# A change to a kernel

A Trainium2 kernel in Tile for eight cores. Each change is traced through the code before it is run; then its result is given, and at the end why.

## The inputs

From the reference program:

~~~python
D_MODEL = 1024
BATCH = 1
SEQ = 1024
DEPTH = 1
PLE_DIM = 256
WIDTH_A = 1024
CONV_A = 3
WIDTH_B = 1024
CONV_B = 31
N_GROUPS = 4
EXPERTS_PER_GROUP = 8
N_EXPERTS = N_GROUPS * EXPERTS_PER_GROUP
TOP_K_IN_GROUP = 2
D_EXPERT = 512
ROW_BLOCK = 128
EPS = 1e-6
IN_COLS = 3 * WIDTH_A + 2 * WIDTH_B + 2 * D_MODEL
kernel_name = "hybrid_conv_conformer_hiermoe_ple"
_drawn_inputs = setup_float32
def setup_float32(seed: int = 0) -> dict:
    key = jax.random.key(0)
    ks = jax.random.split(key, 32)
    n = lambda k, shape, s: jax.random.normal(k, shape, jnp.float32) * s
    L, D = DEPTH, D_MODEL
    return {
        "x": n(ks[0], (BATCH, SEQ, D), 1.0),
        "p": n(ks[1], (DEPTH, BATCH, SEQ, PLE_DIM), 1.0),
        "mix_norm_g": 1.0 + n(ks[2], (L, D), 0.02),
        "w_in": n(ks[3], (L, D, IN_COLS), D ** -0.5),
        "conv_a_w": n(ks[4], (L, CONV_A, WIDTH_A), CONV_A ** -0.5),
        "w_out_a": n(ks[5], (L, WIDTH_A, D), WIDTH_A ** -0.5),
        "conv_b_w": n(ks[6], (L, CONV_B, WIDTH_B), CONV_B ** -0.5),
        "conv_b_b": n(ks[7], (L, WIDTH_B), 0.02),
        "ln_b_g": 1.0 + n(ks[8], (L, WIDTH_B), 0.02),
        "ln_b_b": n(ks[9], (L, WIDTH_B), 0.02),
        "w_out_b": n(ks[10], (L, WIDTH_B, D), WIDTH_B ** -0.5),
        "b_gate": n(ks[11], (L, 2 * D), 0.02),
        "w_o": n(ks[12], (L, D, D), D ** -0.5),
        "ffn_norm_g": 1.0 + n(ks[13], (L, D), 0.02),
        "w_router_group": n(ks[14], (L, D, N_GROUPS), D ** -0.5),
        "b_router_group": n(ks[15], (L, N_GROUPS), 0.01),
        "w_router_expert": n(ks[16], (L, D, N_EXPERTS), D ** -0.5),
        "b_router_expert": n(ks[17], (L, N_EXPERTS), 0.01),
        "w_exp_gate": n(ks[18], (L, N_EXPERTS, D, D_EXPERT), D ** -0.5),
        "w_exp_up": n(ks[19], (L, N_EXPERTS, D, D_EXPERT), D ** -0.5),
        "w_exp_down": n(ks[20], (L, N_EXPERTS, D_EXPERT, D), D_EXPERT ** -0.5),
        "ple_norm_g": 1.0 + n(ks[21], (L, D), 0.02),
        "w_ple_gate": n(ks[22], (L, D, D), D ** -0.5),
        "w_ple_proj": n(ks[23], (L, PLE_DIM, D), PLE_DIM ** -0.5),
        "final_norm_g": 1.0 + n(ks[24], (D,), 0.02),
    }
def setup_float32(seed=0):
    import zlib
    import numpy as np
    out = dict(_drawn_inputs(seed))
    spreads = {}
    factors = {'conv_b_b': 3.19,
     'ln_b_g': 4.443,
     'ln_b_b': 10.896,
     'b_gate': 4.237,
     'b_router_group': 64.0,
     'b_router_expert': 20.176,
     'ple_norm_g': 64.0,
     'final_norm_g': 8.122,
     'ffn_norm_g': 3.361}
    for name, (base, spread) in spreads.items():
        noise = np.random.default_rng([zlib.crc32(name.encode()), seed]).standard_normal(out[name].shape)
        drawn = base * np.exp(spread * noise) if base else spread * noise
        out[name] = __import__('jax').numpy.asarray(drawn.astype(out[name].dtype))
    for name, factor in factors.items():
        out[name] = (out[name] * factor).astype(out[name].dtype)
    return out
def setup_inputs():
    return {k: jnp.asarray(v).astype(jnp.bfloat16) for k, v in setup_float32(0).items()}
~~~

## The kernel

This version passes the check below. Lines that stand in the diff are not repeated here, as marked.

~~~python
import concourse.bass as bass
# ... lines 2 to 7 stand in the diff
ACTF = mybir.ActivationFunctionType
AX = mybir.AxisListType
GROUPS = [list(range(8))]
MESH8 = ("core_a", "core_b", "hbm")
def input_shard_spec():
    return {
        "p": (None, None, MESH8, None),
        "conv_a_w": (None, None, MESH8),
        "conv_b_w": (None, None, MESH8),
        "conv_b_b": (None, MESH8),
    }
def kernel(tc, ins, outs):
    nc = tc.nc
    out = outs[0]
    V, S, G, PE = nc.vector, nc.scalar, nc.gpsimd, nc.tensor
    pid = nc.partition_id()
    from contextlib import ExitStack
    es = ExitStack()
    with es:
        const = es.enter_context(tc.sbuf_pool(name="const", bufs=1))
        big = es.enter_context(tc.sbuf_pool(name="big", bufs=1))
        act = es.enter_context(tc.sbuf_pool(name="act", bufs=1))
        work = es.enter_context(tc.sbuf_pool(name="work", bufs=2))
        es2 = ExitStack()
        early = es2.enter_context(tc.sbuf_pool(name="early", bufs=1))
        ps = es.enter_context(tc.psum_pool(name="ps", bufs=3))
        psa = es.enter_context(tc.psum_pool(name="psa", bufs=1))
        dram = es.enter_context(tc.tile_pool(name="dram", bufs=1, space=bass.MemoryType.DRAM))
        x_d = ins["x"]
        idf = const.tile([128, 128], F32, name="idf")
        G.memset(idf[:], 0.0)
        G.affine_select(out=idf[:], in_=idf[:], compare_op=ALU.not_equal, fill=1.0, base=0,
                        pattern=[[-1, 128]], channel_multiplier=1)
        idb = const.tile([128, 128], BF, name="idb")
        V.tensor_copy(out=idb[:], in_=idf[:])
        onesf = const.tile([128, 128], F32, name="onesf")
# ... lines 44 to 49 stand in the diff
        nc.scalar.dma_start(out=prg[:], in_=ins["mix_norm_g"][0, :].rearrange("(k p) -> k p", p=128))
        xall = big.tile([128, 8, 1024], BF, name="xall", tag="S2")
        xt = [xall[:, b, :] for b in range(8)]
        win = big.tile([128, 7, 8, 128], BF, name="win", tag="S3")
        w_in = ins["w_in"]
        def load_x(b):
            nc.sync.dma_start(out=xt[b], in_=x_d[0, b * 128:(b + 1) * 128, :])
        def load_w(part):
            nc.sync.dma_start(
                out=win[:, part, :, :],
                in_=w_in[0, :, bass.ds(pid * 128 + part * 1024, 128)].rearrange("(k p) c -> p k c", p=128))
        for b in range(4):
            load_x(b)
        load_w(4)
# ... lines 64 to 70 stand in the diff
        prm = const.tile([32, 128], BF, name="prm")
        nc.vector.memset(prm[:], 0.0)
        nc.gpsimd.dma_start(out=prm[0:3, :], in_=ins["conv_a_w"][0, :, :])
        nc.gpsimd.dma_start(out=prm[3:4, :], in_=ins["conv_b_b"][:, :])
        nc.gpsimd.dma_start(out=prm[6:14, :], in_=ins["ln_b_g"][0, :].rearrange("(k p) -> k p", p=128))
        nc.gpsimd.dma_start(out=prm[14:22, :], in_=ins["ln_b_b"][0, :].rearrange("(k p) -> k p", p=128))
        nc.sync.dma_start(out=prm[4:5, :], in_=ins["b_gate"][:, bass.ds(pid * 128, 128)])
        nc.sync.dma_start(out=prm[5:6, :], in_=ins["b_gate"][:, bass.ds(pid * 128 + 1024, 128)])
        for part in (1, 2, 0, 5, 6):
            load_w(part)
        wbig = {}
        for n, tg_ in (("w_out_b", "S4"), ("w_out_a", "S5"), ("w_o", "S6")):
            wbig[n] = big.tile([128, 8, 1024], BF, name=n, tag=tg_)
            for q in range(2):
                nc.sync.dma_start(out=wbig[n][:, 4 * q:4 * q + 4, :], in_=ins[n][0, q * 512:(q + 1) * 512, :].rearrange("(k p) c -> p k c", p=128))
        wpp = act.tile([128, 2, 1024], BF, name="wpp")
        nc.sync.dma_start(out=wpp[:], in_=ins["w_ple_proj"][0, :, :].rearrange("(k p) c -> p k c", p=128))
        xown = act.tile([128, 1024], BF, name="xown")
        nc.sync.dma_start(out=xown[:], in_=x_d[0, bass.ds(pid * 128, 128), :])
        pown = act.tile([128, 256], BF, name="pown")
        nc.sync.dma_start(out=pown[:], in_=ins["p"][0, 0, :, :])
        wr = const.tile([128, 8, 36], BF, name="wr")
        nc.gpsimd.dma_start(out=wr[:, :, 0:4], in_=ins["w_router_group"][0, :, :].rearrange("(k p) c -> p k c", p=128))
        nc.gpsimd.dma_start(out=wr[:, :, 4:36], in_=ins["w_router_expert"][0, :, :].rearrange("(k p) c -> p k c", p=128))
# ... lines 95 to 100 stand in the diff
        nc.gpsimd.dma_start(out=gple[:], in_=ins["ple_norm_g"][0:1, :].broadcast_to((128, 1024)))
        gfin = const.tile([128, 1024], BF, name="gfin")
        nc.gpsimd.dma_start(out=gfin[:], in_=ins["final_norm_g"][:].unsqueeze(0).broadcast_to((128, 1024)))
        pq_ = ps.tile([128, 8], BF, name="pq_", tag="tp")
        PE.transpose(pq_[:], prg[:], idb[0:8, 0:8])
        gmix = const.tile([128, 8], F32, name="gmix")
        V.tensor_copy(out=gmix[:], in_=pq_[:])
        def rstd_of(ss, name, n=1):
            ms = work.tile([128, n], F32, name=name + "m", tag=f"ms{n}")
            V.tensor_scalar(out=ms[:], in0=ss, scalar1=1.0 / 1024, scalar2=1e-6, op0=ALU.mult, op1=ALU.add)
            r = work.tile([128, n], F32, name=name + "r", tag=f"rs{n}")
            G.tensor_tensor(out=r[:], in0=ms[:], in1=neghalf[:].broadcast_to((128, n)), op=ALU.pow)
            return r
        hhi = big.tile([128, 8, 1024], F16, name="hhi", tag="S0")
        hlo = big.tile([128, 8, 1024], F16, name="hlo", tag="S1")
        Rb = early.tile([128, 1024], F32, name="Rb")
        for hf in range(2):
            hs = slice(hf * 512, (hf + 1) * 512)
            for k in range(8):
                tp = ps.tile([128, 512], BF, name="tp", tag="tp")
                for b in range(4):
                    PE.transpose(tp[:, b * 128:(b + 1) * 128], xall[:, hf * 4 + b, k * 128:(k + 1) * 128], idb[:])
                S.activation(out=hhi[:, k, hs], in_=tp[:], func=ACTF.Copy, scale=gmix[:, k:k + 1])
                V.scalar_tensor_tensor(out=hlo[:, k, hs], in0=tp[:], scalar=gmix[:, k:k + 1],
                                       in1=hhi[:, k, hs], op0=ALU.mult, op1=ALU.subtract)
            ss = work.tile([128, 4], F32, name="ssx")
            for b in range(4):
                sq = work.tile([128, 1024], BF, name="sq", tag="w2k", bufs=5)
                if b % 2 == 0:
                    S.activation(out=sq[:], in_=xt[hf * 4 + b], func=ACTF.Square, accum_out=ss[:, b:b + 1])
                else:
                    V.scalar_tensor_tensor(out=sq[:], in0=xt[hf * 4 + b], scalar=1.0, in1=xt[hf * 4 + b],
                                           op0=ALU.mult, op1=ALU.mult, accum_out=ss[:, b:b + 1])
# ... lines 134 to 140 stand in the diff
        pp = ps.tile([128, 32], BF, name="pp", tag="tp")
        PE.transpose(pp[:], prm[:], idb[0:32, 0:32])
        par = const.tile([128, 32], F32, name="par")
        V.tensor_copy(out=par[:], in_=pp[:])
# ... lines 145 to 151 stand in the diff
            PE.transpose(pw[:, c, :], cro[:, c, :, :].rearrange("m j i -> m (j i)"), idb[0:8, 0:8])
        wst = const.tile([128, 4, 8], BF, name="wst")
        V.tensor_copy(out=wst[:], in_=pw[:])
        dmask = const.tile([128, 32], F32, name="dmask")
        V.tensor_reduce(out=dmask[:], in_=idf[:].rearrange("p (j i) -> p i j", i=32), axis=AX.X, op=ALU.add)
        ws = early.tile([128, 4, 8, 32], F16, name="ws")
        V.scalar_tensor_tensor(out=ws[:].rearrange("p c m i -> p (c m) i"),
                               in0=wst[:].rearrange("p c m -> p (c m)").unsqueeze(2).broadcast_to((128, 32, 32)), scalar=0.5,
                               in1=dmask[:].unsqueeze(1).broadcast_to((128, 32, 32)), op0=ALU.mult, op1=ALU.mult)
        UW = 1056
        u2 = early.tile([128, 2, UW + 4], F16, name="u2", tag="u2")
        V.memset(u2[:, :, 0:30], 0.0)
        V.memset(u2[:, :, 1054:UW + 4], 0.0)
        us_ = big.tile([128, 4, 2, UW], F16, name="us_", tag="S2")
        sendA = early.tile([128, 8, 128], F32, name="sendA", tag="sA")
        sendG = early.tile([128, 8, 2, 128], F32, name="sendG")
        sendB = early.tile([128, 8, 128], F32, name="sendB", tag="sB")
        s = early.tile([128, 1026], F32, name="s", tag="s")
        V.memset(s[:, 0:2], 0.0)
        def proj(part, h, tag="mm"):
            p_ = ps.tile([128, 512], F32, name=f"pj{part}", tag=tag, bufs=3)
            for k in range(8):
                PE.matmul(p_[:], win[:, part, k, :], hhi[:, k, h * 512:(h + 1) * 512], start=(k == 0), stop=False)
                PE.matmul(p_[:], win[:, part, k, :], hlo[:, k, h * 512:(h + 1) * 512], start=False, stop=(k == 7))
            return p_
        def scaled(p_, h, name):
            t = work.tile([128, 512], F32, name=name, tag="w2k", bufs=5)
            V.tensor_tensor(out=t[:], in0=p_[:], in1=Rb[:, h * 512:(h + 1) * 512], op=ALU.mult)
            return t
        for h in range(2):
            us = slice(30 + h * 512, 30 + (h + 1) * 512)
            th = scaled(proj(4, h), h, "th")
            S.activation(out=th[:], in_=th[:], func=ACTF.Tanh, scale=0.5)
            tv = scaled(proj(3, h), h, "tv")
            V.scalar_tensor_tensor(out=tv[:], in0=th[:], scalar=1.0, in1=tv[:], op0=ALU.add, op1=ALU.mult)
            S.activation(out=u2[:, 0, us], in_=tv[:], func=ACTF.Copy)
            V.tensor_tensor(out=u2[:, 1, us], in0=tv[:], in1=u2[:, 0, us], op=ALU.subtract)
        for c in range(4):
            for j in range(4):
                nc.sync.dma_start(out=us_[32 * j:32 * j + 32, c, :, :], in_=u2[32 * c:32 * c + 32, :, j:j + UW])
        for h in range(2):
            acs = scaled(proj(1, h), h, "acs")
            V.tensor_tensor(out=acs[:], in0=acs[:], in1=Rb[:, h * 512:(h + 1) * 512], op=ALU.mult)
            pax = proj(2, h)
            V.tensor_tensor(out=s[:, 2 + h * 512:2 + (h + 1) * 512], in0=acs[:], in1=pax[:], op=ALU.mult)
        for h in range(2):
            pc = ps.tile([128, 512], F32, name="pc", tag="mm", bufs=3)
            for m in range(8):
                for q in range(2):
                    for c in range(4):
                        o = h * 512 + 4 * m
                        PE.matmul(pc[32 * c:32 * c + 32, :], ws[:, c, m, :], us_[:, c, q, o:o + 512],
                                  start=(m == 0 and q == 0), stop=(m == 7 and q == 1))
            S.activation(out=sendB[:, 4 * h:4 * h + 4, :], in_=pc[:].rearrange("p (b t) -> p b t", t=128),
                         func=ACTF.Identity, bias=par[:, 3:4])
        def a2a(dst, src, pat):
            with tc.collective(replica_groups=GROUPS, shared_outs=[dst], sems=1) as cc:
                (rs,) = cc.sems
                inc = cc.remote_dma_broadcast_einops(dst, src, remote_sem=rs, rearrange=pat)
                cc.wait_inc(rs, 16, acquire=[dst])
        def allgather(dst, src, pat):
            with tc.collective(replica_groups=GROUPS, shared_outs=[dst], sems=1) as cc:
                (rs,) = cc.sems
                cc.remote_dma_broadcast_einops(dst, src, remote_sem=rs, repeat=pat)
                cc.wait_inc(rs, 16, acquire=[dst])
        recvA = early.tile([128, 8, 128], F32, name="recvA")
        recvG = early.tile([128, 8, 2, 128], F32, name="recvG")
        recvB = early.tile([128, 8, 128], F32, name="recvB")
        a2a(recvB[:], sendB[:], "R P S F -> S P R F")
        for h in range(2):
            c1 = work.tile([128, 512], F32, name="c1", tag="w2k", bufs=5)
            V.tensor_scalar(out=c1[:], in0=s[:, 2 + h * 512:2 + h * 512 + 512], scalar1=par[:, 2:3], scalar2=None, op0=ALU.mult)
            V.scalar_tensor_tensor(out=c1[:], in0=s[:, 1 + h * 512:1 + h * 512 + 512], scalar=par[:, 1:2], in1=c1[:],
                                   op0=ALU.mult, op1=ALU.add)
            V.scalar_tensor_tensor(out=c1[:], in0=s[:, h * 512:h * 512 + 512], scalar=par[:, 0:1], in1=c1[:],
                                   op0=ALU.mult, op1=ALU.add)
            tb = scaled(proj(0, h), h, "tb")
            V.tensor_tensor(out=sendA[:, 4 * h:4 * h + 4, :], in0=c1[:].rearrange("p (b t) -> p b t", t=128),
                            in1=tb[:].rearrange("p (b t) -> p b t", t=128), op=ALU.mult)
        a2a(recvA[:], sendA[:], "R P S F -> S P R F")
        for h in range(2):
            for j in range(2):
                tg = scaled(proj(5 + j, h), h, "tg")
# ... lines 235 to 240 stand in the diff
            S.activation(out=hi[:], in_=src, func=ACTF.Copy)
            V.tensor_tensor(out=lo[:], in0=src, in1=hi[:], op=ALU.subtract)
            return hi, lo
        def ymat(w, hi, lo, hb):
            py = ps.tile([128, 4, 128], F32, name="py", tag="mm", bufs=3)
            for db in range(4):
                for r in range(8):
                    wsl = wbig[w][:, r, (hb * 4 + db) * 128:(hb * 4 + db + 1) * 128]
                    PE.matmul(py[:, db, :], wsl, hi[:, r, :], start=(r == 0), stop=False)
                    PE.matmul(py[:, db, :], wsl, lo[:, r, :], start=False, stop=(r == 7))
            return py
        uh = early.tile([128, 8, 128], F16, name="ucth", tag="sph", bufs=2)
        S.activation(out=uh[:], in_=recvB[:], func=ACTF.Copy)
# ... lines 254 to 260 stand in the diff
        sqb = early.tile([128, 8, 128], F32, name="sqb", tag="sB")
        S.activation(out=sqb[:], in_=dd[:], func=ACTF.Square)
# ... lines 263 to 271 stand in the diff
        for r in range(8):
            S.activation(out=ubf[:, r, :], in_=dd[:, r, :], func=ACTF.Silu, scale=par[:, LNG + r:LNG + r + 1], bias=par[:, LNB + r:LNB + r + 1])
        uh, ul = split(ubf[:], "ub")
        yb = early.tile([128, 8, 128], F32, name="yb", tag="s")
        for hb in range(2):
            py = ymat("w_out_b", uh, ul, hb)
            S.activation(out=yb[:, hb * 4:hb * 4 + 4, :], in_=py[:], func=ACTF.Copy)
        sah, sal = split(recvA[:], "sa")
        mg = early.tile([128, 8, 128], F32, name="mg", tag="sA")
        for hb in range(2):
            hb4 = slice(hb * 4, hb * 4 + 4)
            V.scalar_tensor_tensor(out=yb[:, hb4, :], in0=recvG[:, hb4, 1, :], scalar=1.0, in1=yb[:, hb4, :], op0=ALU.add, op1=ALU.mult)
            py = ymat("w_out_a", sah, sal, hb)
            V.scalar_tensor_tensor(out=mg[:, hb4, :], in0=recvG[:, hb4, 0, :], scalar=1.0, in1=py[:], op0=ALU.add, op1=ALU.mult)
            V.tensor_tensor(out=mg[:, hb4, :], in0=mg[:, hb4, :], in1=yb[:, hb4, :], op=ALU.add)
        mh, ml = split(mg[:], "mg")
        x2 = act.tile([128, 1024], F32, name="x2")
        for h in range(2):
            po = ps.tile([128, 512], F32, name="po", tag="mm", bufs=3)
            for r in range(8):
                PE.matmul(po[:], mh[:, r, :], wbig["w_o"][:, r, h * 512:(h + 1) * 512], start=(r == 0), stop=False)
# ... lines 293 to 315 stand in the diff
            PE.matmul(pr[:], h2T[:, k, :], wrf[:, k, :], start=(k == 0), stop=(k == 7))
        lg = work.tile([128, 36], F32, name="lg")
        V.tensor_tensor(out=lg[:], in0=pr[:], in1=brb[:], op=ALU.add)
        gm = work.tile([128, 1], F32, name="gm")
        V.reduce_max(out=gm[:], in_=lg[:, 0:4], axis=AX.X)
        ngm = work.tile([128, 1], F32, name="ngm")
        V.tensor_scalar(out=ngm[:], in0=gm[:], scalar1=-1.0, scalar2=None, op0=ALU.mult)
        eg = work.tile([128, 4], F32, name="eg")
        gs = work.tile([128, 1], F32, name="gs")
        S.activation(out=eg[:], in_=lg[:, 0:4], func=ACTF.Exp, bias=ngm[:], accum_out=gs[:])
        pen = work.tile([128, 4], F32, name="pen")
        V.tensor_scalar(out=pen[:], in0=lg[:, 0:4], scalar1=gm[:], scalar2=-1e30, op0=ALU.is_lt, op1=ALU.mult)
        el = work.tile([128, 4, 8], F32, name="el")
        V.tensor_tensor(out=el[:], in0=lg[:, 4:36].rearrange("p (g e) -> p g e", e=8),
                        in1=pen[:].unsqueeze(2).broadcast_to((128, 4, 8)), op=ALU.add)
        elf = el[:].rearrange("p g e -> p (g e)")
        t8 = work.tile([128, 8], F32, name="t8")
        V.max(out=t8[:], in_=elf)
        nv1 = work.tile([128, 1], F32, name="nv1")
        V.tensor_scalar(out=nv1[:], in0=t8[:, 0:1], scalar1=-1.0, scalar2=None, op0=ALU.mult)
        ex = work.tile([128, 32], F32, name="ex")
        S.activation(out=ex[:], in_=elf, func=ACTF.Exp, bias=nv1[:])
        wm = work.tile([128, 32], F32, name="wm")
        den = work.tile([128, 1], F32, name="den")
        V.scalar_tensor_tensor(out=wm[:], in0=elf, scalar=t8[:, 1:2], in1=ex[:], op0=ALU.is_ge, op1=ALU.mult, accum_out=den[:])
        V.tensor_tensor(out=den[:], in0=den[:], in1=gs[:], op=ALU.mult)
        V.reciprocal(out=den[:], in_=den[:])
# ... lines 343 to 405 stand in the diff
            PE.transpose(tpp[:, k, :], pown[:, k * 128:(k + 1) * 128], idb[:])
        pT = act.tile([128, 2, 128], BF, name="pT")
        V.tensor_copy(out=pT[:], in_=tpp[:])
        for h in range(2):
            pq = ps.tile([128, 512], F32, name="pq", tag="mm")
            for k in range(2):
                PE.matmul(pq[:], pT[:, k, :], wpp[:, k, h * 512:(h + 1) * 512], start=(k == 0), stop=(k == 1))
            pg = ps.tile([128, 512], F32, name="pgg", tag="tp")
            for k in range(8):
                PE.matmul(pg[:], hpT[:, k, :], wbig["w_ple_gate"][:, k, h * 512:(h + 1) * 512], start=(k == 0), stop=(k == 7))
            tg = work.tile([128, 512], F32, name="tg", tag="w2k", bufs=5)
            S.activation(out=tg[:], in_=pg[:], func=ACTF.Tanh, scale=0.5)
            V.scalar_tensor_tensor(out=tg[:], in0=tg[:], scalar=1.0, in1=pq[:], op0=ALU.add, op1=ALU.mult)
# ... lines 419 to 427 stand in the diff
        nc.sync.dma_start(out=out[0, :, :].rearrange("(r p) f -> p r f", p=128), in_=oall[:])
~~~

## The check

Each version is built for the chip and then run in the instruction-level simulator with its race detector on. The run must end, and the outputs must be finite and agree with the reference within bounds. A version can fail by a data race, a semaphore race, a deadlock, NaN or inf, wrong values, a read of memory that it has not written, or a refusal by the build. The simulator fills memory that was never written with NaN and refuses most reads of bytes that still belong to an earlier tile. Tile gives a tile its slot at its first write; tiles of one tag take their slots in the order in which the code first writes them, while other ready work may be reordered; a deadlock over slots is found when the kernel is built. The race detector takes semaphore waits and drains, with what follows from them, as order. Queue order serves between TensorE's matmuls and transposes, except in the row-tile case below; on another engine it does not order a compute instruction's write after an earlier compute instruction's read, whatever the distance. It also counts as data races, when nothing orders them, two engines on one PSUM bank and 32-partition quadrant, reads included; two matmuls from different row tiles of one tiling mode into one bank and quadrant; and two Pool instructions in which different Q7 cores both read or both write the same 16 partitions, the cores being counted from each operand's start partition. A wait on an engine's compute instruction covers its earlier compute instructions. Most reads of SBUF or PSUM bytes last written under another tensor's name are refused, padding included.

## Change 1, to the kernel above

~~~diff
--- before.py
+++ after.py
@@ -2,6 +2,7 @@
 import concourse.tile as tile
 from concourse import mybir
 F32 = mybir.dt.float32
+I32 = mybir.dt.int32
 F16 = mybir.dt.float16
 BF = mybir.dt.bfloat16
 ALU = mybir.AluOpType
@@ -44,6 +45,20 @@
         V.memset(onesf[:], 1.0)
         onesh = const.tile([128, 128], F16, name="onesh")
         V.memset(onesh[:], 1.0)
+        onesb = const.tile([128, 128], BF, name="onesb")
+        V.memset(onesb[:], 1.0)
+        upb = const.tile([128, 128], BF, name="upb")
+        G.affine_select(out=upb[:], in_=onesb[:], compare_op=ALU.is_ge, fill=0.0, base=0,
+                        pattern=[[1, 128]], channel_multiplier=-1)
+        iot = const.tile([128, 512], F16, name="iot")
+        G.iota(iot[:], pattern=[[1, 512]], base=0, channel_multiplier=0, allow_small_or_imprecise_dtypes=True)
+        V.memset(iot[:, 511:512], -5000.0)
+        tok1 = const.tile([128, 8], F32, name="tok1")
+        G.iota(tok1[:], pattern=[[128, 8]], base=1, channel_multiplier=1, allow_small_or_imprecise_dtypes=True)
+        Hd = dram.tile([1024, 1024], BF, name="Hd")
+        Yd = dram.tile([1024, 1024], BF, name="Yd")
+        zt = work.tile([128, 1024], BF, name="zt", tag="w2k", bufs=5)
+        V.memset(zt[:], 0.0)
         neghalf = const.tile([128, 1], F32, name="neghalf")
         V.memset(neghalf[:], -0.5)
         prg = const.tile([8, 128], BF, name="prg")
@@ -64,7 +79,7 @@
         load_w(3)
         for b in range(4, 8):
             load_x(b)
-        crow = const.tile([8, 4, 128], BF, name="crow")
+        crow = early.tile([8, 4, 128], BF, name="crow")
         nc.vector.memset(crow[:], 0.0)
         nc.gpsimd.dma_start(out=crow[0:7, :, :], in_=ins["conv_b_w"][0, 0:28, :].rearrange("(m j) c -> m j c", j=4))
         nc.gpsimd.dma_start(out=crow[7:8, 0:3, :], in_=ins["conv_b_w"][0:1, 28:31, :])
@@ -95,6 +110,7 @@
         brb = const.tile([128, 36], BF, name="brb")
         nc.gpsimd.dma_start(out=brb[:, 0:4], in_=ins["b_router_group"][0:1, :].broadcast_to((128, 4)))
         nc.gpsimd.dma_start(out=brb[:, 4:36], in_=ins["b_router_expert"][0:1, :].broadcast_to((128, 32)))
+        nc.gpsimd.dma_start(out=Yd[:].rearrange("(b p) n -> p b n", p=128), in_=zt[:].unsqueeze(1).broadcast_to((128, 8, 1024)))
         gff = const.tile([128, 1024], BF, name="gff")
         nc.gpsimd.dma_start(out=gff[:], in_=ins["ffn_norm_g"][0:1, :].broadcast_to((128, 1024)))
         gple = const.tile([128, 1024], BF, name="gple")
@@ -134,7 +150,7 @@
             r = rstd_of(ss[:], "x", 4)
             pb = ps.tile([128, 512], F32, name="pb", tag="tp")
             for b in range(4):
-                dg = work.tile([128, 128], F32, name="dg")
+                dg = work.tile([128, 128], F32, name="dg", bufs=2)
                 V.tensor_scalar(out=dg[:], in0=idf[:], scalar1=r[:, b:b + 1], scalar2=None, op0=ALU.mult)
                 PE.matmul(pb[:, b * 128:(b + 1) * 128], onesf[:], dg[:], start=True, stop=True)
             S.activation(out=Rb[:, hs], in_=pb[:], func=ACTF.Copy)
@@ -145,7 +161,7 @@
         hbias = const.tile([128, 2], F32, name="hbias")
         V.tensor_scalar(out=hbias[:], in0=par[:, 4:6], scalar1=0.5, scalar2=None, op0=ALU.mult)
         LNG, LNB = 6, 14
-        cro = const.tile([8, 4, 4, 32], BF, name="cro")
+        cro = early.tile([8, 4, 4, 32], BF, name="cro")
         V.tensor_copy(out=cro[:], in_=crow[:].rearrange("m j (c i) -> m c j i", c=4))
         pw = ps.tile([128, 4, 8], BF, name="pw", tag="tp")
         for c in range(4):
@@ -235,6 +251,12 @@
                 S.activation(out=sendG[:, 4 * h:4 * h + 4, j, :], in_=tg[:].rearrange("p (b t) -> p b t", t=128),
                              func=ACTF.Tanh, scale=0.5, bias=hbias[:, j:j + 1])
         a2a(recvG[:].rearrange("p r i t -> p r (i t)"), sendG[:].rearrange("p r i t -> p r (i t)"), "R P S F -> S P R F")
+        wgu, wdn = [], []
+        for e in range(4):
+            wt = big.tile([128, 2, 8, 512], BF, name=f"wgu{e}", tag=f"S{(2, 3, 0, 1)[e]}")
+            for j, n in enumerate(("w_exp_gate", "w_exp_up")):
+                nc.sync.dma_start(out=wt[:, j], in_=ins[n][0, bass.ds(pid + 8 * e, 1), :, :].rearrange("o (k p) c -> p (o k) c", p=128))
+            wgu.append(wt)
         def split(src, nm):
             hi = early.tile([128, 8, 128], F16, name=nm + "h", tag="sph", bufs=2)
             lo = early.tile([128, 8, 128], F16, name=nm + "l", tag="spl", bufs=2)
@@ -254,7 +276,7 @@
         pm = psa.tile([128, 128], F32, name="pm", tag="ln")
         for r in range(8):
             PE.matmul(pm[:], onesh[:], uh[:, r, :], start=(r == 0), stop=(r == 7))
-        mu = work.tile([128, 128], F32, name="mu")
+        mu = work.tile([128, 128], F32, name="mu", bufs=1)
         V.tensor_scalar(out=mu[:], in0=pm[:], scalar1=1.0 / 1024, scalar2=None, op0=ALU.mult)
         dd = early.tile([128, 8, 128], F32, name="dd", tag="u2")
         V.tensor_tensor(out=dd[:], in0=recvB[:], in1=mu[:].unsqueeze(1).broadcast_to((128, 8, 128)), op=ALU.subtract)
@@ -263,9 +285,9 @@
         pv = psa.tile([128, 128], F32, name="pv", tag="ln")
         for r in range(8):
             PE.matmul(pv[:], onesf[:], sqb[:, r, :], start=(r == 0), stop=(r == 7))
-        var = work.tile([128, 128], F32, name="var")
+        var = work.tile([128, 128], F32, name="var", bufs=1)
         V.tensor_scalar(out=var[:], in0=pv[:], scalar1=1.0 / 1024, scalar2=1e-6, op0=ALU.mult, op1=ALU.add)
-        rsb = work.tile([128, 128], F32, name="rsb")
+        rsb = work.tile([128, 128], F32, name="rsb", bufs=1)
         G.tensor_tensor(out=rsb[:], in0=var[:], in1=neghalf[:].broadcast_to((128, 128)), op=ALU.pow)
         V.tensor_tensor(out=dd[:], in0=dd[:], in1=rsb[:].unsqueeze(1).broadcast_to((128, 8, 128)), op=ALU.mult)
         ubf = early.tile([128, 8, 128], F32, name="ubf", tag="sB")
@@ -293,23 +315,28 @@
                 PE.matmul(po[:], ml[:, r, :], wbig["w_o"][:, r, h * 512:(h + 1) * 512], start=False, stop=(r == 7))
             V.scalar_tensor_tensor(out=x2[:, h * 512:(h + 1) * 512], in0=po[:], scalar=0.5, in1=xown[:, h * 512:(h + 1) * 512],
                                    op0=ALU.mult, op1=ALU.add)
+        for q in range(2):
+            wt = big.tile([128, 2, 4, 1024], BF, name=f"wdn{q}", tag=f"S{4 + q}")
+            for j in range(2):
+                nc.sync.dma_start(out=wt[:, j], in_=ins["w_exp_down"][0, bass.ds(pid + 8 * (2 * q + j), 1), :, :].rearrange("o (k p) c -> p (o k) c", p=128))
+            wdn.append(wt)
         es2.close()
         late = es.enter_context(tc.sbuf_pool(name="late", bufs=1))
-        junk = late.tile([128, 1024], BF, name="junk", tag="E2")
+        junk = late.tile([128, 1024], BF, name="junk", tag="hE", bufs=2)
         ss2 = work.tile([128, 1], F32, name="ss2")
         S.activation(out=junk[:], in_=x2[:], func=ACTF.Square, accum_out=ss2[:])
         r2 = rstd_of(ss2[:], "f")
-        h2 = late.tile([128, 1024], F32, name="h2", tag="A4")
+        h2 = late.tile([128, 1024], F32, name="h2", tag="ah", bufs=2)
         V.scalar_tensor_tensor(out=h2[:], in0=x2[:], scalar=r2[:], in1=gff[:], op0=ALU.mult, op1=ALU.mult)
-        h2T = late.tile([128, 8, 128], F32, name="h2T", tag="B4")
-        h2Tb = late.tile([128, 8, 128], BF, name="h2Tb")
+        h2b = late.tile([128, 1024], BF, name="h2b", tag="oh")
+        S.activation(out=h2b[:], in_=h2[:], func=ACTF.Copy)
+        h2T = late.tile([128, 8, 128], F32, name="h2T", tag="ah", bufs=2)
         for hb in range(2):
             tq = ps.tile([128, 4, 128], F32, name="tq", tag="mm")
             for k in range(4):
                 PE.transpose(tq[:, k, :], h2[:, (hb * 4 + k) * 128:(hb * 4 + k + 1) * 128], idf[:])
             V.tensor_copy(out=h2T[:, hb * 4:hb * 4 + 4, :], in_=tq[:])
-            S.activation(out=h2Tb[:, hb * 4:hb * 4 + 4, :], in_=tq[:], func=ACTF.Copy)
-        wrf = const.tile([128, 8, 36], F32, name="wrf")
+        wrf = late.tile([128, 8, 36], F32, name="wrf")
         V.tensor_copy(out=wrf[:], in_=wr[:])
         pr = ps.tile([128, 36], F32, name="pr", tag="mm")
         for k in range(8):
@@ -343,63 +370,142 @@
         Gw = act.tile([128, 8, 4], F32, name="Gw")
         V.tensor_scalar(out=Gw[:].rearrange("p e g -> p g e"), in0=wm[:].rearrange("p (g e) -> p g e", e=8),
                         scalar1=den[:], scalar2=None, op0=ALU.mult)
-        h2all = big.tile([128, 8, 1024], BF, name="h2all", tag="S6")
         Gall = act.tile([128, 8, 4], F32, name="Gall")
-        allgather(h2all[:], h2Tb[:].rearrange("p k t -> p (k t)"), "R p f -> S p R f")
         a2a(Gall[:], Gw[:], "R P S F -> S P R F")
-        h2v = h2all[:].rearrange("p r (k t) -> p r k t", t=128)
-        part_d = dram.tile([1024, 1024], BF, name="part_d")
-        acc = [late.tile([128, 1024], F32, name=f"acc{b}") for b in range(4)]
-        for h in range(2):
-          for e in range(4):
-            wgu = big.tile([128, 2, 8, 512], BF, name="wgu", tag=f"S{e}")
-            wg, wu = wgu[:, 0], wgu[:, 1]
-            wd = big.tile([128, 4, 1024], BF, name="wd", tag=f"S{4+e%2}")
-            nc.sync.dma_start(out=wg, in_=ins["w_exp_gate"][0, bass.ds(pid + 8 * e, 1), :, :].rearrange("o (k p) c -> p (o k) c", p=128))
-            nc.sync.dma_start(out=wu, in_=ins["w_exp_up"][0, bass.ds(pid + 8 * e, 1), :, :].rearrange("o (k p) c -> p (o k) c", p=128))
-            nc.sync.dma_start(out=wd[:], in_=ins["w_exp_down"][0, bass.ds(pid + 8 * e, 1), :, :].rearrange("o (k p) c -> p (o k) c", p=128))
-            if True:
-                ahT = late.tile([128, 4, 512], BF, name="ahT", bufs=2)
+        allgather(Hd[:], h2b[:], "R p f -> S (R p) f")
+        Mgb = work.tile([128, 4, 8], BF, name="Mgb")
+        V.tensor_scalar(out=Mgb[:], in0=Gall[:].rearrange("p b g -> p g b"), scalar1=0.0, scalar2=None, op0=ALU.is_gt)
+        Mf = Mgb[:].rearrange("p g b -> p (g b)")
+        ptot = ps.tile([128, 32], F32, name="ptot", tag="tp")
+        PE.matmul(ptot[:], onesb[:], Mf, start=True, stop=True)
+        ppre = ps.tile([128, 32], F32, name="ppre", tag="tp")
+        PE.matmul(ppre[:], upb[:], Mf, start=True, stop=True)
+        tot = work.tile([128, 32], F32, name="tot")
+        V.tensor_copy(out=tot[:], in_=ptot[:])
+        incl = work.tile([128, 32], F32, name="incl")
+        V.tensor_tensor_scan(out=incl[:], data0=onesf[:, 0:32], data1=tot[:], initial=0.0, op0=ALU.mult, op1=ALU.add)
+        excl = work.tile([128, 32], F32, name="excl")
+        V.tensor_tensor(out=excl[:], in0=incl[:], in1=tot[:], op=ALU.subtract)
+        NCH = 3
+        ivf = work.tile([1, 2, NCH, 4], F32, name="ivf")
+        iv = act.tile([1, 2 * NCH * 4 + 1], I32, name="iv")
+        for c in range(NCH):
+            for w_, src in ((0, excl[0:1, 0:32:8]), (1, incl[0:1, 7:32:8])):
+                V.tensor_scalar(out=ivf[:, w_, c, :], in0=src, scalar1=-511.0 * c, scalar2=0.0, op0=ALU.add, op1=ALU.max)
+        V.tensor_scalar(out=ivf[:], in0=ivf[:], scalar1=511.0, scalar2=None, op0=ALU.min)
+        V.tensor_tensor(out=ivf[:, 1], in0=ivf[:, 1], in1=ivf[:, 0], op=ALU.subtract)
+        V.tensor_scalar(out=ivf[:, 1], in0=ivf[:, 1], scalar1=1.0, scalar2=None, op0=ALU.max)
+        V.tensor_copy(out=iv[:, 0:24], in_=ivf[:].rearrange("p w c g -> p (w c g)"))
+        V.tensor_copy(out=iv[:, 24:25], in_=incl[0:1, 31:32])
+        slot = work.tile([128, 8], F32, name="slot")
+        V.tensor_tensor(out=excl[:], in0=excl[:], in1=ppre[:], op=ALU.add)
+        V.tensor_tensor(out=excl[:], in0=excl[:], in1=Mf, op=ALU.mult)
+        V.tensor_reduce(out=slot[:], in_=excl[:].rearrange("p (g b) -> p b g", g=4), axis=AX.X, op=ALU.add)
+        V.tensor_scalar(out=slot[:], in0=slot[:], scalar1=-1.0, scalar2=None, op0=ALU.add)
+        gsum = work.tile([128, 8], F32, name="gsum")
+        V.tensor_reduce(out=gsum[:], in_=Gall[:], axis=AX.X, op=ALU.add)
+        vals = work.tile([128, 8, 4], F16, name="vals")
+        V.tensor_copy(out=vals[:, :, 0], in_=tok1[:])
+        V.tensor_copy(out=vals[:, :, 1], in_=gsum[:])
+        V.tensor_tensor(out=vals[:, :, 2], in0=gsum[:], in1=vals[:, :, 1], op=ALU.subtract)
+        ET = mybir.EngineType
+        hTs = late.tile([128, 8, 1024], BF, name="hTs")
+        V.memset(hTs[:, :, 512:1024], 0.0)
+        yTs = big.tile([128, 8, 1024], BF, name="yTs", tag="S6")
+        def chunk(c):
+            slc = slot
+            if c:
+                slc = work.tile([128, 8], F32, name="slc")
+                V.tensor_scalar(out=slc[:], in0=slot[:], scalar1=-511.0 * c, scalar2=None, op0=ALU.add)
+            oh = late.tile([128, 8, 512], F16, name="oh", tag="oh")
+            for b in range(8):
+                V.tensor_scalar(out=oh[:, b, :], in0=iot[:], scalar1=slc[:, b:b + 1], scalar2=None, op0=ALU.is_equal)
+            pi = ps.tile([128, 4, 4], F32, name="pi", tag="tp")
+            for i in range(4):
+                for b in range(8):
+                    PE.matmul(pi[:, i, 0:3], oh[:, b, i * 128:(i + 1) * 128], vals[:, b, 0:3], start=(b == 0), stop=(b == 7))
+            idxs = work.tile([128, 4], I32, name="idxs")
+            V.tensor_scalar(out=idxs[:], in0=pi[:, :, 0], scalar1=-1.0, scalar2=None, op0=ALU.add)
+            idxg = work.tile([128, 4], I32, name="idxg")
+            V.tensor_scalar(out=idxg[:], in0=pi[:, :, 0], scalar1=-1.0, scalar2=0.0, op0=ALU.add, op1=ALU.max)
+            wsl = work.tile([128, 4], F32, name="wsl")
+            V.tensor_copy(out=wsl[:], in_=pi[:, :, 1])
+            V.tensor_tensor(out=wsl[:], in0=wsl[:], in1=pi[:, :, 2], op=ALU.add)
+            _, vn = nc.values_load_multi_w_load_instructions(iv[0:1, 12 + 4 * c:16 + 4 * c], engines=[ET.PE, ET.Activation], min_val=1, max_val=511)
+            _, vb = nc.values_load_multi_w_load_instructions(iv[0:1, 4 * c:4 * c + 4], engines=[ET.DVE, ET.Activation], min_val=0, max_val=511)
+            for i in range(4):
+                rw = late.tile([128, 1024], BF, name="rw", tag="rw", bufs=4)
+                G.indirect_dma_start(out=rw[:], out_offset=None, in_=Hd[:, :],
+                                     in_offset=bass.IndirectOffsetOnAxis(ap=idxg[:, i:i + 1], axis=0))
+                tpx = ps.tile([128, 8, 128], BF, name="tpx", tag="tp")
+                for k in range(8):
+                    PE.transpose(tpx[:, k, :], rw[:, k * 128:(k + 1) * 128], idb[:])
+                if i % 2 == 0:
+                    V.tensor_copy(out=hTs[:, :, i * 128:(i + 1) * 128], in_=tpx[:])
+                else:
+                    S.activation(out=hTs[:, :, i * 128:(i + 1) * 128], in_=tpx[:], func=ACTF.Copy)
+            pes = [PE.shape_register(g) for g in range(4)]
+            acs_ = [S.shape_register(g) for g in range(4)]
+            for g in range(4):
+                PE.move_shape([pes[g]], [[(1, vn[g])]])
+                S.move_shape([acs_[g]], [[(1, vn[g])]])
+            for g in range(4):
+                hE = late.tile([128, 8, 512], BF, name="hE", tag="hE", bufs=2)
+                V.tensor_copy(out=hE[:], in_=hTs[:, :, bass.ds(vb[g], 512)])
+                ah = late.tile([128, 4, 512], BF, name="ah", tag="ah", bufs=2)
                 for ft in range(4):
                     pg = ps.tile([128, 512], F32, name="pg", tag="mm")
                     for k in range(8):
-                        PE.matmul(pg[:], wg[:, k, ft * 128:(ft + 1) * 128], h2v[:, 4 * h:4 * h + 4, k, :], start=(k == 0), stop=(k == 7))
+                        PE.matmul(pg[:].shape_from_register(pes[g]), wgu[g][:, 0, k, ft * 128:(ft + 1) * 128],
+                                  hE[:, k, :].shape_from_register(pes[g]), start=(k == 0), stop=(k == 7))
                     sg = work.tile([128, 512], F32, name="sg", tag="w2k", bufs=5)
-                    S.activation(out=sg[:], in_=pg[:], func=ACTF.Silu)
-                    pu = ps.tile([128, 512], F32, name="pu", tag="tp")
+                    S.activation(out=sg[:].shape_from_register(acs_[g]), in_=pg[:].shape_from_register(acs_[g]), func=ACTF.Silu)
+                    pu = ps.tile([128, 512], F32, name="pu", tag="mm")
                     for k in range(8):
-                        PE.matmul(pu[:], wu[:, k, ft * 128:(ft + 1) * 128], h2v[:, 4 * h:4 * h + 4, k, :], start=(k == 0), stop=(k == 7))
-                    V.tensor_tensor(out=ahT[:, ft, :], in0=sg[:], in1=pu[:], op=ALU.mult)
-                for tb in range(4):
-                    b = h * 4 + tb
-                    for dh in range(2):
-                        pd = ps.tile([128, 512], F32, name="pd", tag="mm")
-                        for ft in range(4):
-                            PE.matmul(pd[:], ahT[:, ft, tb * 128:(tb + 1) * 128], wd[:, ft, dh * 512:(dh + 1) * 512], start=(ft == 0), stop=(ft == 3))
-                        if e == 0:
-                            V.tensor_scalar(out=acc[b % 4][:, dh * 512:(dh + 1) * 512], in0=pd[:], scalar1=Gall[:, b, e:e + 1], scalar2=None, op0=ALU.mult)
-                        else:
-                            V.scalar_tensor_tensor(out=acc[b % 4][:, dh * 512:(dh + 1) * 512], in0=pd[:], scalar=Gall[:, b, e:e + 1],
-                                                   in1=acc[b % 4][:, dh * 512:(dh + 1) * 512], op0=ALU.mult, op1=ALU.add)
-          for b in range(4 * h, 4 * h + 4):
-            ob = work.tile([128, 1024], BF, name="ob", tag="w2k", bufs=5)
-            S.activation(out=ob[:], in_=acc[b % 4][:], func=ACTF.Copy)
-            nc.sync.dma_start(out=part_d[b * 128:(b + 1) * 128, :], in_=ob[:])
-        ymoe = late.tile([128, 1024], BF, name="ymoe")
+                        PE.matmul(pu[:].shape_from_register(pes[g]), wgu[g][:, 1, k, ft * 128:(ft + 1) * 128],
+                                  hE[:, k, :].shape_from_register(pes[g]), start=(k == 0), stop=(k == 7))
+                    V.tensor_tensor(out=ah[:, ft, :], in0=sg[:], in1=pu[:], op=ALU.mult)
+                for db in range(8):
+                    py = ps.tile([128, 512], F32, name="pd", tag="mm")
+                    for ft in range(4):
+                        PE.matmul(py[:].shape_from_register(pes[g]), wdn[g // 2][:, g % 2, ft, db * 128:(db + 1) * 128],
+                                  ah[:, ft, :].shape_from_register(pes[g]), start=(ft == 0), stop=(ft == 3))
+                    if db % 2 == 0:
+                        V.tensor_copy(out=yTs[:, db, bass.ds(vb[g], 512)], in_=py[:])
+                    else:
+                        S.activation(out=yTs[:, db, bass.ds(vb[g], 512)], in_=py[:], func=ACTF.Copy)
+            for i in range(4):
+                tpo = ps.tile([128, 8, 128], BF, name="tpo", tag="tp")
+                for k in range(8):
+                    PE.transpose(tpo[:, k, :], yTs[:, k, i * 128:(i + 1) * 128], idb[:])
+                yr = late.tile([128, 1024], BF, name="yr", tag="rw", bufs=4)
+                if i % 2 == 0:
+                    V.tensor_scalar(out=yr[:], in0=tpo[:].rearrange("p k t -> p (k t)"), scalar1=wsl[:, i:i + 1], scalar2=None, op0=ALU.mult)
+                else:
+                    S.activation(out=yr[:], in_=tpo[:].rearrange("p k t -> p (k t)"), func=ACTF.Copy, scale=wsl[:, i:i + 1])
+                G.indirect_dma_start(out=Yd[:, :], out_offset=bass.IndirectOffsetOnAxis(ap=idxs[:, i:i + 1], axis=0),
+                                     in_=yr[:], in_offset=None, bounds_check=1023, oob_is_err=False)
+        chunk(0)
+        total = nc.values_load(iv[0:1, 24:25], min_val=0, max_val=1024)
+        with tc.If(total > 511):
+            chunk(1)
+            chunk(2)
+        ymoe = late.tile([128, 1024], BF, name="ymoe", tag="oh")
         from concourse.kernels.custom_comms.mesh import tile_mesh_reducescatter_device
-        tile_mesh_reducescatter_device(tc, ymoe[:], part_d[:], "R (S p) n -> S p n", replica_groups=GROUPS)
-        wbig["w_ple_gate"] = big.tile([128, 8, 1024], BF, name="wpleg", tag="S6")
+        tile_mesh_reducescatter_device(tc, ymoe[:], Yd[:], "R (S p) n -> S p n", replica_groups=GROUPS)
+        wbig["w_ple_gate"] = big.tile([128, 8, 1024], BF, name="wpleg", tag="S2")
         nc.sync.dma_start(out=wbig["w_ple_gate"][:], in_=ins["w_ple_gate"][0, :, :].rearrange("(k p) c -> p k c", p=128))
         V.tensor_tensor(out=x2[:], in0=x2[:], in1=ymoe[:], op=ALU.add)
         ss3 = work.tile([128, 1], F32, name="ss3")
+        junk = late.tile([128, 1024], BF, name="junk", tag="hE", bufs=2)
         S.activation(out=junk[:], in_=x2[:], func=ACTF.Square, accum_out=ss3[:])
         r3 = rstd_of(ss3[:], "p")
-        hp = late.tile([128, 1024], BF, name="hp", tag="C2")
+        hp = late.tile([128, 1024], BF, name="hp", tag="rw", bufs=4)
         V.scalar_tensor_tensor(out=hp[:], in0=x2[:], scalar=r3[:], in1=gple[:], op0=ALU.mult, op1=ALU.mult)
         tp3 = ps.tile([128, 8, 128], BF, name="tp3", tag="tp")
         for k in range(8):
             PE.transpose(tp3[:, k, :], hp[:, k * 128:(k + 1) * 128], idb[:])
-        hpT = late.tile([128, 8, 128], BF, name="hpT", tag="D2")
+        hpT = late.tile([128, 8, 128], BF, name="hpT", tag="rw", bufs=4)
         V.tensor_copy(out=hpT[:], in_=tp3[:])
         tpp = ps.tile([128, 2, 128], BF, name="tpp", tag="tp")
         for k in range(2):
@@ -419,9 +525,10 @@
             V.scalar_tensor_tensor(out=x2[:, h * 512:(h + 1) * 512], in0=tg[:], scalar=0.5, in1=x2[:, h * 512:(h + 1) * 512],
                                    op0=ALU.mult, op1=ALU.add)
         ss4 = work.tile([128, 1], F32, name="ss4")
+        junk = late.tile([128, 1024], BF, name="junk", tag="hE", bufs=2)
         S.activation(out=junk[:], in_=x2[:], func=ACTF.Square, accum_out=ss4[:])
         r4 = rstd_of(ss4[:], "o")
-        ofin = late.tile([128, 1024], BF, name="ofin", tag="C2")
+        ofin = late.tile([128, 1024], BF, name="ofin", tag="rw", bufs=4)
         V.scalar_tensor_tensor(out=ofin[:], in0=x2[:], scalar=r4[:], in1=gfin[:], op0=ALU.mult, op1=ALU.mult)
         oall = big.tile([128, 8, 1024], BF, name="oall", tag="S0")
         allgather(oall[:], ofin[:], "R p f -> S p R f")
~~~

### Trace

**Step 1. The diff in order.**
- Constants: `onesb`, `upb`, `iot`, `tok1`, DRAM `Hd`/`Yd`, and a zero tile `zt` on tag w2k.
- `crow` and `cro` move to `early`. `dg` gets `bufs=2`; `mu`, `var`, `rsb` get `bufs=1`.
- A Pool-queue DMA zeroes `Yd`.
- `wgu0..3` prefetch into S2, S3, S0, S1. `wdn0..1` prefetch into S4, S5.
- The late tiles are retagged to hE, ah, oh and rw. `h2b` replaces `h2Tb`, and `wrf` moves to `late`.
- The dense expert loop becomes a routed one: prefix sums, `iv`, gather, matmuls with register shapes, scatter, and chunks 1 and 2 under `tc.If`.
- The tail: the reduce-scatter reads `Yd`, `wpleg` goes to S2, and `junk` is allocated afresh at each use.

**Step 2. Constants.** Each of `onesb`, `upb`, `iot` and `tok1` is written whole before use. `iot[:, 511:512]` becomes -5000, so a chunk offers 511 usable slots. `tok1` runs from 1 to 1024, exact in F32 and later in F16. The Pool operands are all SBUF. `zt` is fully memset before `Yd` is filled, and that fill covers 8 × 128 rows.

**Step 3. Does SBUF still fit?** Bytes per partition, from visible tiles rounded to 32:
- const: 10,848, of which 6,144 are the three gain tiles.
- big: seven tags of 16,384 = 114,688.
- act: 4,096 + 2,048 + 512 + 4,096 + 512 + 3 × 128 = 11,648.
- work: w2k 10,240, `dg` 1,024, `mu`/`var`/`rsb` 1,536, and about 3,712 of small double-buffered tiles, near 16,512.
- early: about 57,536.
- late: hTs 16,384, hE 16,384, ah 8,192, oh 8,192, rw 8,192, wrf 1,152 = 58,496.

The early phase totals about 211,232 and the late phase about 212,192. The Trainium skill gives about 208 KiB usable, or 212,992. Both fit on this count, though the late phase leaves only about 800 bytes, so a refusal for space remains a small risk.

**Step 4. Slot order of the prefetches.** `wgu0` follows `us_` in S2, `wgu1` follows `win` in S3, and `wgu2`/`wgu3` follow `hhi`/`hlo`. Their last readers are the convolution and `proj(5 + j, h)`, both written earlier in the code. `wdn0/1` follow `w_out_b` and `w_out_a`, last read by `ymat`. `yTs` follows `w_o` in S6. `wpleg` takes S2 after `wgu0`. No cycle appears.

**Step 5. Late tags.** hE serves `junk`, then hE tiles, then later `junk` tiles. ah serves `h2`, `h2T`, then `ah`. oh serves `h2b`, `oh`, `ymoe`. The last reader of `h2b` is the allgather into `Hd`, and nothing after the first `oh` needs `h2b`.

**Step 6. Routing indices.** `Mf` is [128, 32], group-major. `ptot` and `ppre` each hold a whole single-matmul result. The scan gives inclusive totals, and `excl` gives each block's start. For chunk 0, `iv[0:4]` is the start clipped to 511, and `iv[12:16]` is the count, floored at 1. Entry 24 is the total. All 25 entries of `iv` are written before `values_load`. Offsets 0..511 with width 512 reach column 1022 at most, so `hTs` and `yTs` are not exceeded.

**Step 7. One-hot and gather.** `pi[:, i, 0:3]` opens four groups one after another in one bank. Each closes before the next `start`, and a first matmul clears bits, not data, so earlier results survive. Only columns 0..2 are read. `idxg` is clamped at zero, so `rw` is filled with valid rows. `hTs` columns 0..511 come from the four copies of `tpx` and 512..1023 from the memset. The full read into `hE` is therefore of written bytes.

**Step 8. How much of the expert tiles is written?** The instructions are `PE.matmul(pg[:].shape_from_register(pes[g]), ...)` and `S.activation(out=sg[:].shape_from_register(acs_[g]), in_=pg[:].shape_from_register(acs_[g]), ...)`. The register shape is `[[(1, vn[g])]]`, so vn columns are written per partition, with `max_val=511`. With 1024 tokens choosing two of 32 experts, an even spread gives vn near 64. The read of `pg` has the same shape and stays inside what was written.

**Step 9. Who reads past vn?** `V.tensor_tensor(out=ah[:, ft, :], in0=sg[:], in1=pu[:], op=ALU.mult)` reads all 512 columns of both inputs. `pu` is also produced only through `shape_from_register(pes[g])`. For g=0, ft=0 and vn=64, columns 64..511 of `sg` and `pu` have no writer under those names. Could anything fill them? No memset of `sg` or `pu` exists between allocation and read. Even at the largest vn, 511, column 511 remains unwritten.

**Step 10. What lies there?** `sg` sits on tag w2k, whose five slots earlier held `sq`, `th`, `c1`, `tb` and others, each under another name. `pu` sits on tag mm, whose banks held `py`, `po`, `tq` and `pr`. The check refuses most reads of bytes last written under another tensor's name. The slots may well hold finite numbers that never reach a valid output, but the read itself is refused. This happens at the first `ft` of the first group, whatever the schedule.

**Step 11. The same pattern in the down projection.** `py` is written for vn columns, then `V.tensor_copy(out=yTs[:, db, bass.ds(vb[g], 512)], in_=py[:])` reads 512. Later groups overwrite the excess columns, so the author's scheme tolerates garbage numerically. The stale read nevertheless recurs on VectorE and ScalarE.

**Step 12. Remaining places.** `yTs` columns 0..511 are all written, since group 0 starts at 0 with width 512. The scatter's empty slots carry -1 against `bounds_check=1023`; the Trainium skill does not say how a negative index is treated. The tail tiles are written in full before they are read.

**Step 13. Weighing.** Space is tight but adds up, and no slot cycle shows. The full-width read of `sg` and `pu` after a register-shaped write is certain in chunk 0 and precedes the scatter. The forecast is a refusal of a read of stale or unwritten bytes at that multiply, with a build refusal over shape registers or space as the lesser possibility.

Verdict before the run: it reads memory that it has not written, or goes out of bounds (chance of passing: 17 in 100).

### Result

The version read memory that it had not written, or went out of bounds.

~~~text
concourse.bass_interp.WorkerFailure: Worker process crashed during simulation: 1 (exit code 1), 2 (exit code 1), 3 (exit code 1), 4 (exit code 1), 5 (exit code 1), 6 (exit code 1), 7 (exit code 1), 8 (exit code 1)
Worker 1 raised RuntimeError: Attempt to read data for sbuf tensor sg_1569 (id: 152) accessed memory that's potentially conflicting with
- c1_750 (line 238, id: 81)
(The other workers' errors are in this exception's `raised`, and on stderr.)
~~~

## Trying a fix

Steps 9 and 10 found this fault: the multiply reads all 512 columns of `sg` (`sg_1569`, id 152) after a `vn`-wide Silu, and the rest still belongs to `c1_750` (line 238, id 81). `pu`, and `pd` from step 11, share it. Each needs a full-width first write.

~~~diff
--- before.py
+++ after.py
@@ -460,6 +460,8 @@
                                   hE[:, k, :].shape_from_register(pes[g]), start=(k == 0), stop=(k == 7))
                     sg = work.tile([128, 512], F32, name="sg", tag="w2k", bufs=5)
+                    V.memset(sg[:], 0.0)
                     S.activation(out=sg[:].shape_from_register(acs_[g]), in_=pg[:].shape_from_register(acs_[g]), func=ACTF.Silu)
                     pu = ps.tile([128, 512], F32, name="pu", tag="mm")
+                    V.memset(pu[:], 0.0)
                     for k in range(8):
                         PE.matmul(pu[:].shape_from_register(pes[g]), wgu[g][:, 1, k, ft * 128:(ft + 1) * 128],
@@ -468,4 +470,5 @@
                 for db in range(8):
                     py = ps.tile([128, 512], F32, name="pd", tag="mm")
+                    V.memset(py[:], 0.0)
                     for ft in range(4):
                         PE.matmul(py[:].shape_from_register(pes[g]), wdn[g // 2][:, g % 2, ft, db * 128:(db + 1) * 128],
~~~

The memsets give all 512 columns of `sg`, `pu` and `pd` to their own tiles, so the wide reads meet zeros past `vn`. The first matmul has `start=True` and overwrites its `vn` columns; no space is added and the order of first writes in each tag is kept. The hidden risks lie later: the scatter with index -1, the conditional chunks and the reduce-scatter from `Yd`. A pass is somewhat likelier than not. Chance of passing: 62 in 100.

The patched version passed the check.

The run confirms the three memsets together, none of them alone; the patched version was not run on a chip. They cure the fault for the check and keep the routing. The matmuls into `pu` and `pd` now also wait for a VectorE write of the bank. "Each needs a full-width first write" is too strong: a vn-wide multiply would also cure `sg` and `pu`. An even spread gives a total near 256, so chunks 1 and 2 may not have run.

## Why change 1 failed

The rule is the check's own: most reads of SBUF or PSUM bytes last written under another tensor's name are refused, this multiply's among them. Before the change the Silu and the up matmuls wrote all 512 columns of `sg` and `pu`, which protected the same full-width multiply. The excess columns reach no output: the down matmuls ignore them in `ah`, and in `yTs` they are overwritten, lie past column 511, which no transpose reads, or fall in slots with index -1, provided that those rows are dropped.

On a chip. Only the checker objects to this; by the code and the pages no harm to the result on a chip follows (not run).

The trace in hindsight. The forecast was right, and steps 8 to 10 decided it. Step 3's "seven tags of 16,384" is false: `us_` makes tag S2 4 × 2 × 1056 × 2 = 16,896 bytes, so `big` takes 115,200, the late phase about 212,704, and only about 288 bytes are left on that count. Step 11's "Later groups overwrite the excess columns" fails for group 3, which has no later group; its spare slots get index -1 instead. The failing run settled the build doubts over space and shape registers, since simulation started. Step 10's "may well hold finite numbers" was a guess. Step 12 left the negative index open; the patched version passes with the -1 scatter in place, which settles it for the check, not for a chip.

To carry over. When a change makes writes register-shaped, compare every later reader's width with the written width, and ask whether the tile is fresh on a shared tag or initialised whole under its own name.
